# A change to a kernel

A Trainium2 kernel in raw Bass for eight cores. Each change is traced through the code before it is run; then its result is given, and at the end why.

## The reference

~~~python
import jax, jax.numpy as jnp
from jax import lax
import numpy as np
D_MODEL = 1024
BATCH = 8
SEQ = 2048
DEPTH = 4
DEC_BATCH = 8
DEC_SEQ = 64
PAST_LEN = 1024
CHUNK = 64
D_MIX = D_MODEL
D_POOL = D_MIX // 2
D_CONV = D_MIX - D_POOL
POOL_WINDOWS = (2, 4, 8, 16)
N_POOL_GROUPS = len(POOL_WINDOWS)
POOL_GROUP = D_POOL // N_POOL_GROUPS
POOL_STATE = max(POOL_WINDOWS) - 1
N_CONV_HEADS = 8
CONV_HEAD = D_CONV // N_CONV_HEADS
CONV_WIDTH = 3
D_FF = ((8 * D_MODEL // 3 + 127) // 128) * 128
D_IN = D_POOL + 3 * D_CONV
EPS = 1e-6
kernel_name = "hybrid_pool_shortconv_streaming_encoder_step"
def rmsnorm(x, g):
    xf = x.astype(jnp.float32)
    y = xf * lax.rsqrt(jnp.mean(xf * xf, axis=-1, keepdims=True) + EPS)
    return (y * g.astype(jnp.float32)).astype(x.dtype)
def head_rmsnorm(x, n_heads, g):
    b, t, c = x.shape
    xf = x.astype(jnp.float32).reshape(b, t, n_heads, c // n_heads)
    y = xf * lax.rsqrt(jnp.mean(xf * xf, axis=-1, keepdims=True) + EPS)
    return (y.reshape(b, t, c) * g.astype(jnp.float32)).astype(x.dtype)
def causal_dwconv(x, buf, w):
    t = x.shape[1]
    xp = jnp.concatenate([buf.astype(x.dtype), x], axis=1)
    y = sum(w[k] * xp[:, k:k + t] for k in range(CONV_WIDTH))
    return y, xp[:, -(CONV_WIDTH - 1):]
def multiscale_pool(v, buf, offset):
    b, t, c = v.shape
    L = POOL_STATE
    xp = jnp.concatenate([buf.astype(v.dtype), v], axis=1)
    cs = jnp.cumsum(xp.astype(jnp.float32), axis=1)
    cs0 = jnp.concatenate([jnp.zeros((b, 1, c), jnp.float32), cs], axis=1)
    pos = offset + jnp.arange(t)
    means = []
    for gi, w in enumerate(POOL_WINDOWS):
        sl = slice(gi * POOL_GROUP, (gi + 1) * POOL_GROUP)
        s = cs0[:, L + 1:L + 1 + t, sl] - cs0[:, L + 1 - w:L + 1 - w + t, sl]
        cnt = jnp.minimum(pos + 1, w).astype(jnp.float32)[None, :, None]
        means.append(s / cnt)
    mean = jnp.concatenate(means, axis=-1)
    out = (mean - v.astype(jnp.float32)).astype(v.dtype)
    return out, xp[:, -L:]
def layer(x, pool_buf, conv_buf, ffn_buf, offset, w_in, pool_mix, pool_scale, conv_w,
          g_pool_out, g_conv_out, w_out, g_pre_mix, g_post_mix, g_pre_ffn, g_post_ffn,
          w_up, ffn_conv_w, w_down):
    b, t, _ = x.shape
    h = rmsnorm(x, g_pre_mix)
    z = h @ w_in
    v = z[..., :D_POOL]
    gb = z[..., D_POOL:D_POOL + D_CONV]
    gc = z[..., D_POOL + D_CONV:D_POOL + 2 * D_CONV]
    u = z[..., D_POOL + 2 * D_CONV:]
    pooled, new_pool = multiscale_pool(v, pool_buf, offset)
    ya = jnp.einsum('btgc,gcd->btgd', pooled.reshape(b, t, N_POOL_GROUPS, POOL_GROUP),
                    pool_mix).reshape(b, t, D_POOL) * pool_scale
    conv_out, new_conv = causal_dwconv(gc * u, conv_buf, conv_w)
    yb = gb * conv_out
    mix = jnp.concatenate([head_rmsnorm(ya, N_POOL_GROUPS, g_pool_out),
                           head_rmsnorm(yb, N_CONV_HEADS, g_conv_out)], axis=-1) @ w_out
    x = x + rmsnorm(mix, g_post_mix)
    h = rmsnorm(x, g_pre_ffn)
    up, new_ffn = causal_dwconv(h @ w_up, ffn_buf, ffn_conv_w)
    f = (jax.nn.silu(up[..., :D_FF]) * up[..., D_FF:]) @ w_down
    x = x + rmsnorm(f, g_post_ffn)
    return x, new_pool, new_conv, new_ffn
def setup_inputs(seed: int = 0) -> dict:
    key = jax.random.key(seed)
    ks = jax.random.split(key, 24)
    f32 = jnp.float32
    def nrm(k, shape, scale):
        return jax.random.normal(k, shape, f32) * scale
    def gain(k, shape):
        return 1.0 + 0.02 * jax.random.normal(k, shape, f32)
    return {
        "x_prompt": nrm(ks[0], (BATCH, SEQ, D_MODEL), 1.0),
        "x_sample": nrm(ks[1], (DEC_BATCH, DEC_SEQ, D_MODEL), 1.0),
        "state_pool": nrm(ks[2], (DEPTH, DEC_BATCH, POOL_STATE, D_POOL), 1.0),
        "state_conv": nrm(ks[3], (DEPTH, DEC_BATCH, CONV_WIDTH - 1, D_CONV), 1.0),
        "state_ffn_conv": nrm(ks[4], (DEPTH, DEC_BATCH, CONV_WIDTH - 1, 2 * D_FF), 1.0),
        "w_in": nrm(ks[5], (DEPTH, D_MODEL, D_IN), D_MODEL ** -0.5),
        "pool_mix": nrm(ks[6], (DEPTH, N_POOL_GROUPS, POOL_GROUP, POOL_GROUP), POOL_GROUP ** -0.5),
        "pool_scale": gain(ks[7], (DEPTH, D_POOL)),
        "conv_w": nrm(ks[8], (DEPTH, CONV_WIDTH, D_CONV), CONV_WIDTH ** -0.5),
        "g_pool_out": gain(ks[9], (DEPTH, D_POOL)),
        "g_conv_out": gain(ks[10], (DEPTH, D_CONV)),
        "w_out": nrm(ks[11], (DEPTH, D_MIX, D_MODEL), D_MIX ** -0.5),
        "g_pre_mix": gain(ks[12], (DEPTH, D_MODEL)),
        "g_post_mix": gain(ks[13], (DEPTH, D_MODEL)),
        "g_pre_ffn": gain(ks[14], (DEPTH, D_MODEL)),
        "g_post_ffn": gain(ks[15], (DEPTH, D_MODEL)),
        "w_up": nrm(ks[16], (DEPTH, D_MODEL, 2 * D_FF), D_MODEL ** -0.5),
        "ffn_conv_w": nrm(ks[17], (DEPTH, CONV_WIDTH, 2 * D_FF), CONV_WIDTH ** -0.5),
        "w_down": nrm(ks[18], (DEPTH, D_FF, D_MODEL), D_FF ** -0.5),
        "g_final": gain(ks[19], (D_MODEL,)),
    }
def reference(x_prompt, x_sample, state_pool, state_conv, state_ffn_conv, w_in, pool_mix,
              pool_scale, conv_w, g_pool_out, g_conv_out, w_out, g_pre_mix, g_post_mix,
              g_pre_ffn, g_post_ffn, w_up, ffn_conv_w, w_down, g_final):
    bp = x_prompt.shape[0]
    dt = x_prompt.dtype
    xp, xs = x_prompt, x_sample
    pool_p, conv_p, ffn_p, pool_s, conv_s, ffn_s = [], [], [], [], [], []
    for l in range(DEPTH):
        weights = (w_in[l], pool_mix[l], pool_scale[l], conv_w[l], g_pool_out[l], g_conv_out[l],
                   w_out[l], g_pre_mix[l], g_post_mix[l], g_pre_ffn[l], g_post_ffn[l],
                   w_up[l], ffn_conv_w[l], w_down[l])
        xp, a, c, f = layer(xp,
                            jnp.zeros((bp, POOL_STATE, D_POOL), dt),
                            jnp.zeros((bp, CONV_WIDTH - 1, D_CONV), dt),
                            jnp.zeros((bp, CONV_WIDTH - 1, 2 * D_FF), dt),
                            0, *weights)
        pool_p.append(a); conv_p.append(c); ffn_p.append(f)
        xs, a, c, f = layer(xs, state_pool[l], state_conv[l], state_ffn_conv[l],
                            PAST_LEN, *weights)
        pool_s.append(a); conv_s.append(c); ffn_s.append(f)
    y_prompt = rmsnorm(xp, g_final)
    y_sample = rmsnorm(xs, g_final)
    return (y_prompt, y_sample,
            jnp.stack(pool_p), jnp.stack(conv_p), jnp.stack(ffn_p),
            jnp.stack(pool_s), jnp.stack(conv_s), jnp.stack(ffn_s))
~~~

## The kernel

This version passes the check below. Parts that the changes do not touch are left out, as marked.

~~~python
import numpy as np
from contextlib import ExitStack
import concourse.bass as bass
import concourse.mybir as mybir
from concourse.bass_utils import run_bass_kernel_spmd
F32 = mybir.dt.float32
BF16 = mybir.dt.bfloat16
ALU = mybir.AluOpType
AF = mybir.ActivationFunctionType
PE, ACT, DVE, POOL, SP = "pe", "act", "dve", "pool", "sp"
COMPUTE = (PE, ACT, DVE, POOL)
ENGINES = (PE, ACT, DVE, POOL, SP)
NCORES = 8
L = 4
D = 1024
KT = 8
DFF = 2816
NPAIR = 22
SEQ = 2048
DSEQ = 64
EPS = 1e-6
UNIT = 2048
# ... lines 23 to 28 stand in the diff
PBANK = 512
H0 = 32
NB0 = 1152
PR1 = 896
S1 = 912
NB1 = 976
class Buf:
    def __init__(self, name, t, width, psum=False):
        self.name = name
        self.t = t
        self.width = width
        self.recs = []
        self.psum = psum
# ... lines 42 to 45 left out
        self.eng = eng
# ... lines 47 to 49 left out
        self.kind = kind
        self.cost = cost
        self.group = group
        self.after = after
# ... lines 54 to 61 left out
class Item:
    __slots__ = ("eng", "ops", "cost", "prio", "succ", "need", "ready", "kind", "idx")
    def __init__(self, eng, kind, prio):
        self.eng = eng
        self.ops = []
        self.cost = 0.0
        self.prio = prio
        self.succ = []
        self.need = 0
        self.ready = 0.0
        self.kind = kind
        self.idx = 0
# ... lines 74 to 79 stand in the diff
        self.group = None
        self.ngroup = 0
    def begin(self):
        self.ngroup += 1
        self.group = self.ngroup
    def end(self):
        self.group = None
    def op(self, eng, fn, reads=(), writes=(), dma=False, cost=0.1, kind=None, after=()):
# ... lines 88 to 95 left out
        wr = [(b,) + span(b, lo, hi) for (b, lo, hi) in writes]
        for (b, lo, hi) in rd:
# ... lines 98 to 100 left out
        for (b, lo, hi) in wr:
# ... lines 102 to 104 left out
        for (b, lo, hi) in wr:
            b.recs = [r for r in b.recs if not (lo <= r[0] and r[1] <= hi)]
            b.recs.append((lo, hi, "w", o))
        for (b, lo, hi) in rd:
# ... lines 109 to 112 left out
    def schedule(self):
# ... lines 114 to 125 left out
        for it in items:
            pre = {}
            for o in it.ops:
                for d in o.deps:
                    pre[of[d.seq].idx] = True
                for d in o.after:
                    pre[of[d.seq].idx] = True
            pre.pop(it.idx, None)
            it.need = len(pre)
            for k in pre:
                items[k].succ.append(it)
# ... lines 137 to 143 stand in the diff
        cand = {}
# ... lines 145 to 152 stand in the diff
                    if it.kind == "w" and len(recent) >= 2:
                        s = max(s, recent[-2] - 1.5)
                    c = it.cost
                    if e == ACT and it.kind in ("silu", "root") and it.kind != table:
                        c += 1.4
                    if best is None or s + (0.02 if e == PE else 0.5 * c) < b_start:
                        best, b_start = it, s
# ... lines 160 to 162 left out
            it, s = cand[e]
            queue[e].remove(it)
            streams[e] += it.ops
            left -= 1
            stale.add(e)
            if it.ops[0].is_dma:
# ... lines 169 to 189 stand in the diff
                if e == ACT and it.kind in ("silu", "root"):
                    if it.kind != table:
                        c += 1.4
                    table = it.kind
                free[e] = s + c
                done = s + c
                lat = self.LAT[e]
# ... lines 197 to 203 stand in the diff
    def resolve(self):
        hist = {e: [] for e in (ACT, POOL, SP)}
        for e in ENGINES:
            for k, o in enumerate(self.streams[e]):
                o.pos = k
# ... lines 209 to 216 left out
        for e in ENGINES:
            for o in self.streams[e]:
                last = {}
                for d in o.deps:
                    if d.is_dma:
                        o.waits.append(d)
# ... lines 223 to 226 left out
                for d in last.values():
                    assert d.eng != e or d.pos < o.pos
                    d.signal = True
                    o.waits.append(d)
                if o.dma_prev is not None:
                    o.waits.append(o.dma_prev)
# ... lines 233 to 238 left out
    def emit(self, sems):
        tl = sems["tl"]
        dsem = sems["dma"]
        def run_stream(e, h):
            waited = {}
            for o in self.streams[e]:
                need = {}
                for d in o.waits:
                    if d.is_dma:
                        key = ("dma", d.eng, d.dma_sem)
                        val = d.dma_val
                        sem = dsem[d.eng][d.dma_sem]
                    else:
                        key = ("tl", d.eng)
                        val = d.count
                        sem = tl[d.eng]
# ... lines 255 to 263 left out
                if o.is_dma:
                    ins.then_inc(dsem[o.eng][o.dma_sem], 16)
                elif o.signal:
                    ins.then_inc(tl[o.eng], 1)
# ... lines 268 to 274 left out
class V:
    def __init__(self, b, off, n, dt, p=128):
        self.b = b
        self.off = off
        self.n = n
        self.dt = dt
        self.p = p
        if dt == F32:
            assert off + n <= b.width, (b.name, off, n, b.width)
            self.base = b.t[0:p, off:off + n]
        else:
            assert n % 2 == 0 and off + n // 2 <= b.width, (b.name, off, n, b.width)
            self.base = b.t[0:p, off:off + n // 2].bitcast(BF16)
    def ap(self, lo, hi):
        assert 0 <= lo < hi <= self.n, (self.b.name, lo, hi, self.n)
        return self.base[:, lo:hi]
    def r(self, lo, hi):
        assert 0 <= lo < hi <= self.n, (self.b.name, lo, hi, self.n)
        if self.dt == F32:
            return (self.b, self.off + lo, self.off + hi)
        return (self.b, self.off + lo // 2, self.off + (hi + 1) // 2)
    def rows(self, p):
        return self if p == self.p else V(self.b, self.off, self.n, self.dt, p)
def _fm(vec):
    return np.ascontiguousarray(vec.reshape(-1, 128).T)
def _unit(w, cols):
    k = w.shape[0] // 128
    u = w[:, cols].reshape(k, 128, len(cols)).transpose(1, 0, 2)
# ... lines 303 to 309 stand in the diff
    tab += [("d", i) for i in range(NPAIR // 2)]
    return tab
def pack_weights(w_in, w_out, w_up, w_down):
    tab = unit_table()
    out = np.empty((L, len(tab), 128, UNIT), np.float32)
    r = lambda base, j: np.arange(base + 128 * j, base + 128 * j + 128)
    for l in range(L):
        for q, (kind, i) in enumerate(tab):
# ... lines 318 to 339 left out
def build_nc():
    nc = bass.Bass("TRN2", target_bir_lowering=False)
    tab = unit_table()
    NU = len(tab)
    xp_d = nc.dram_tensor("xp", [SEQ, D], F32, kind="ExternalInput").ap()
    xs_d = nc.dram_tensor("xs", [DSEQ, D], F32, kind="ExternalInput").ap()
    stp_d = nc.dram_tensor("stp", [128, L * 4 * 15], F32, kind="ExternalInput").ap()
    stc_d = nc.dram_tensor("stc", [128, L * 4 * 2], F32, kind="ExternalInput").ap()
    stf_d = nc.dram_tensor("stf", [128, L * 44 * 4], F32, kind="ExternalInput").ap()
    vec_d = nc.dram_tensor("vecs", [128, NV], F32, kind="ExternalInput").ap()
    gain_d = nc.dram_tensor("gains", [L * 4 + 1, D], F32, kind="ExternalInput").ap()
    wts_d = nc.dram_tensor("wts", [L, NU, 128, UNIT], F32, kind="ExternalInput").ap()
    pm_d = nc.dram_tensor("pm", [L, 128, 512], F32, kind="ExternalInput").ap()
    yp_d = nc.dram_tensor("yp", [SEQ, D], F32, kind="ExternalOutput").ap()
    ys_d = nc.dram_tensor("ys", [DSEQ, D], F32, kind="ExternalOutput").ap()
# ... lines 355 to 357 left out
    G_PREM, G_POSTM, G_PREF, G_POSTF, G_FIN = 0, 1, 2, 3, 4 * L
    HW = H0 + NB0
    es = ExitStack()
    with es:
        def sbuf(name, n32):
            t = es.enter_context(nc.sbuf_tensor("sb_" + name, [128, n32], F32))
            return Buf(name, t, n32)
# ... lines 365 to 369 left out
        b_vec = sbuf("vec", NV)
        b_stp = sbuf("stp", L * 4 * 15)
        b_stc = sbuf("stc", L * 4 * 2)
        b_cv = sbuf("cv", L * 4 * 15)
        b_cc = sbuf("cc", L * 4 * 2)
# ... lines 375 to 380 stand in the diff
        R_N = 4 * NB0 + NPAIR * NB0 // 2
        b_r = sbuf("r", R_N)
        pst = es.enter_context(nc.psum_tensor("psum_all", [128, 8 * PBANK], F32))
        b_ps = Buf("ps", pst, 8 * PBANK, psum=True)
        sems = {"tl": {e: es.enter_context(nc.semaphore("tl_" + e)) for e in COMPUTE},
                "dma": {e: [es.enter_context(nc.semaphore("d_%s_%d" % (e, i))) for i in range(8)]
                        for e in (ACT, POOL, SP)}}
        P = Prog()
        xv = [V(b_x, i * D, D, F32) for i in range(9)]
        hv = [V(b_h, kt * HW // 2, HW, BF16) for kt in range(KT)]
        h3 = b_h.t[:, :].bitcast(BF16).rearrange("p (k c) -> p k c", k=KT)
        wslot = [V(b_w, s * UNIT // 2, UNIT, BF16) for s in range(NSLOT)]
        gv = {"post": V(b_g, 0, D, F32), "pre": V(b_g, D, D, F32), "tmp": V(b_tp, D, D, F32)}
        vec = V(b_vec, 0, NV, F32)
# ... lines 395 to 401 stand in the diff
        tmp = [V(b_tp, i * D, D, F32) for i in range(2)]
        junk = [V(b_tp, i * D, D, BF16) for i in range(2)]
        hst = [V(b_hs, i * 512, D, BF16) for i in range(2)]
        o = 0
        def take(n, cnt, dt=F32):
            nonlocal o
            w = n if dt == F32 else n // 2
            vs = [V(b_r, o + i * w, n, dt) for i in range(cnt)]
# ... lines 410 to 424 left out
        cat = [V(b_r, cat_off + kt * NB0 // 2, NB0, BF16) for kt in range(KT)]
        o = 0
        fa = take(NB0, 4)
        actv = take(NB0, NPAIR, BF16)
        assert o <= R_N, o
        def vcol(l, off):
            c = l * NV_L + off
# ... lines 432 to 445 stand in the diff
        def act_op(out_ap, out_rs, in_ap, in_rs, func, n, psum, scale=None, bias=None, accum=None, kind=None):
            kw = {}
            reads, writes = list(in_rs), list(out_rs)
            if scale is not None:
                if isinstance(scale, tuple):
                    kw["scale"] = scale[0]
                    reads.append(scale[1])
                else:
                    kw["scale"] = scale
            if bias is not None:
                kw["bias"] = bias[0]
                reads.append(bias[1])
            if accum is not None:
                kw["accum_out"] = accum[0]
                writes.append(accum[1])
            after = ()
            if kind is not None:
                after = order["root" if kind == "silu" else "silu"][-1:]
            ob = P.op(ACT, lambda h: h.activation(out=out_ap, in_=in_ap, func=func, **kw), reads=reads, writes=writes,
                      cost=t_act(n, psum, bias is not None or isinstance(scale, tuple)) + (0.19 if accum else 0.0),
                      kind=kind, after=after)
            if kind is not None:
                order[kind].append(ob)
        def act(out, in_, func, **kw):
            (ov, olo, ohi), (iv, ilo, ihi) = out, in_
            act_op(ov.ap(olo, ohi), [ov.r(olo, ohi)], iv.ap(ilo, ihi), [iv.r(ilo, ihi)], func, ihi - ilo, iv.b.psum, **kw)
        def tt(eng, out, in0, in1, op):
            (ov, olo, ohi), (av, alo, ahi), (bv, blo, bhi) = out, in0, in1
            oa, aa, ba = ov.ap(olo, ohi), av.ap(alo, ahi), bv.ap(blo, bhi)
            P.op(eng, lambda h: h.tensor_tensor(oa, aa, ba, op),
                 reads=[av.r(alo, ahi), bv.r(blo, bhi)], writes=[ov.r(olo, ohi)],
                 cost=t_dve(ohi - olo) if eng == DVE else t_pool(ohi - olo))
        def stt_op(oa, ors, aa, ars, scalar, ba, brs, op0, op1, n):
            reads = list(ars) + list(brs)
            if isinstance(scalar, tuple):
                sc = scalar[0]
                reads.append(scalar[1])
# ... lines 483 to 489 stand in the diff
                   bv.ap(blo, bhi), [bv.r(blo, bhi)], op0, op1, ohi - olo)
        def ts(out, in0, scalar, op):
            (ov, olo, ohi), (av, alo, ahi) = out, in0
            oa, aa = ov.ap(olo, ohi), av.ap(alo, ahi)
            sc, sr = scalar
            P.op(DVE, lambda h: h.tensor_scalar(oa, aa, sc, None, op), reads=[av.r(alo, ahi), sr],
                 writes=[ov.r(olo, ohi)], cost=0.12 + 0.0006 * (ohi - olo))
        def copy(eng, out_ap, out_r, in_ap, in_r):
            if eng == ACT:
                act_op(out_ap, [out_r], in_ap, [in_r], AF.Copy, 4, True)
            else:
                P.op(eng, lambda h: h.tensor_copy(out_ap, in_ap), reads=[in_r], writes=[out_r],
                     cost=0.3 if eng == POOL else 0.09)
        def vcopy(eng, out, in_):
            (ov, olo, ohi), (iv, ilo, ihi) = out, in_
            copy(eng, ov.ap(olo, ohi), ov.r(olo, ohi), iv.ap(ilo, ihi), iv.r(ilo, ihi))
        def memset(eng, out, val):
# ... lines 507 to 515 stand in the diff
                ring[0] += 1
            s = ring[0]
            ring[0] += n
            return [(s + i) % 8 for i in range(n)]
        memset(DVE, (ones128, 0, 128), 1.0 / 128)
        memset(DVE, (onesblk, 0, 128), 0.0)
        oa = onesblk.base[0:64, 0:64]
        P.op(DVE, lambda h: h.memset(oa, 1.0 / 64), writes=[onesblk.r(0, 128)])
# ... lines 524 to 541 stand in the diff
                done_upto = min(wstate["live"]) if wstate["live"] else wstate["used"]
                if q - NSLOT >= done_upto or (limit is not None and limit <= 0):
# ... lines 544 to 550 stand in the diff
        def next_unit(kind):
            q = wstate["used"]
            wstate["used"] += 1
            (_, ui) = wseq[q]
            assert tab[ui][0] == kind, (tab[ui], kind)
            wstate["live"].add(q)
            if wstate["issued"] <= q:
                issue_weights()
            assert wstate["issued"] > q
            return wslot[q % NSLOT], q
        def release(q):
            wstate["live"].discard(q)
            issue_weights()
        ss_ctr = [0]
        def ss_col(p):
            c = ss_ctr[0] % 32
# ... lines 567 to 606 stand in the diff
        def tiles_of(bi):
            ts_ = []
# ... lines 609 to 658 stand in the diff
                def z_mm(c, bank, j, ui, half):
                    ws = zu[j][ui][0]
                    a, n = H0 + c["a"], c["n"]
                    P.begin()
                    for kt in range(KT):
# ... lines 664 to 668 left out
                def z_part(j, ci, i):
# ... lines 670 to 697 left out
                    for k in range(j + 1):
# ... lines 699 to 701 left out
                        else:
                            ext = w - 2 * sh
                            dst = Tk[k]
                            tt(POOL, (dst, 16 - ext, 16 + n), (cur, off - ext, off + n),
                               (cur, off - ext - sh, off + n - sh), ALU.add)
# ... lines 707 to 712 stand in the diff
                    bu = zbank(0)
                    z_mm(c, bu, j, 1, 0)
                    tt(DVE, (cu, 2, 2 + n), (bu, 0, n), (gc, 0, n), ALU.mult)
# ... lines 716 to 729 stand in the diff
                        e = 2 + (n if bi == 0 else PR1 - a)
                        copy(POOL, b_cc.t[:, o2:o2 + 2], (b_cc, o2, o2 + 2), cu.ap(e - 2, e), cu.r(e - 2, e))
                        if samp:
                            e = 16 + n
                            copy(POOL, b_stp.t[:, o15:o15 + 15], (b_stp, o15, o15 + 15), v.ap(e - 15, e),
                                 v.r(e - 15, e))
# ... lines 736 to 776 stand in the diff
                            a, p = t["a"], t["p"]
                            P.begin()
                            for kt in (2 * ui, 2 * ui + 1):
                                for hf in range(2):
                                    c0_ = (kt % 2) * D + hf * 512
                                    mm((banks[2 * pk + hf], 0, 512), (lhs[kt], a, a + p), (ws, c0_, c0_ + 512),
                                       kt == 0, kt == nk - 1)
                            P.end()
# ... lines 785 to 795 stand in the diff
                    P.op(DVE, lambda h, o_=hc_ap, i_=hs_ap: h.tensor_copy(o_, i_),
                         reads=[hv[kt].r(H0 + NB0 - 2, H0 + NB0) for kt in range(KT)],
                         writes=[(b_hc, l * KT, l * KT + KT)])
                else:
                    hc_ap = b_hc.t[:, l * KT:l * KT + KT].bitcast(BF16).rearrange("p (k c) -> p k c", c=2)
                    hd_ap = h3[:, :, H0 - 2:H0]
                    P.op(DVE, lambda h, o_=hd_ap, i_=hc_ap: h.tensor_copy(o_, i_),
# ... lines 803 to 809 stand in the diff
                    for kt in range(KT):
                        mm((bank, lo, lo + n), (ws, kt * 256 + t_ * 128, kt * 256 + t_ * 128 + 128),
                           (hv[kt], H0 + a, H0 + a + n), kt == 0, kt == KT - 1)
                    P.end()
                def conv(dst, pieces, jt, state, tail):
# ... lines 815 to 867 left out
                def u_full(i, ws):
                    fs = []
                    for t_ in range(2):
# ... lines 871 to 886 left out
                        else:
                            ks = take_banks(2, True)
                            base = ks[0] * PBANK
                            u_mm(ws, t_, banks[ks[0]], 0, -2, 512)
                            u_mm(ws, t_, banks[ks[1]], 0, 510, NB1 - 510)
# ... lines 892 to 905 stand in the diff
                if last_layer and bi == 1:
                    dma(SP, offn_d, b_uo.t[:, :], reads=[(b_uo, 0, b_uo.width)])
                    for (bp_, bs_, dd) in ((b_cv, b_stp, opool_d), (b_cc, b_stc, oconv_d)):
                        for s, bb in enumerate((bp_, bs_)):
                            dma(SP, dd[s], bb.t[:, :], reads=[(bb, 0, bb.width)])
                boundary = last_layer and bi == 0
                if boundary:
                    load_gain("tmp", G_PREM)
                du = [next_unit("d") for _ in range(NPAIR // 2)]
                waiting = []
                groups = [[t] for t in tiles[:-NLAST]] + [tiles[-NLAST:]]
# ... lines 917 to 934 stand in the diff
        P.resolve()
        run = P.emit(sems)
        with nc.Block() as block:
            @block.sync
            def _(h):
                run(SP, h)
            @block.scalar
            def _(h):
# ... lines 943 to 997 left out
~~~

## The check

Each version is built for the chip and then run in the instruction-level simulator with its race detector on. The run must end, and the outputs must be finite and agree with the reference within bounds. A version can fail by a data race, a semaphore race, a deadlock, NaN or inf, wrong values, a read of memory that it has not written, or a refusal by the build. The simulator fills memory that was never written with NaN and refuses most reads of bytes that still belong to an earlier tile.

## Change 1, to the kernel above

~~~diff
--- before.py
+++ after.py
@@ -23,6 +23,8 @@
 NSLOT = 14
 NLEAD = 3
 NLAST = 2
+EARLY = (0, 2)
+ZORDER = (3, 2, 1, 0)
 V_PSCALE, V_GPOOL, V_GCONV, V_CW, V_FW = 0, 4, 8, 12, 24
 NV_L = 156
 NV = L * NV_L
@@ -74,6 +76,7 @@
 class Prog:
     DMA_RING = 8
     LOOK = {PE: 24, ACT: 48, DVE: 48, POOL: 40, SP: 24}
+    PE_SLACK = 1.0
     LAT = {PE: 0.25, ACT: 0.12, DVE: 0.10, POOL: 0.12, SP: 0.0}
     def __init__(self):
         self.ops = []
@@ -137,7 +140,7 @@
         queue = {e: [it for it in items if it.eng == e] for e in ENGINES}
         free = {e: 0.0 for e in ENGINES}
         table = "none"
-        link = {"w": 0.0, "t": 0.0, "d": 0.0}
+        link = 0.0
         streams = {e: [] for e in ENGINES}
         recent = []
         left = len(items)
@@ -145,8 +148,12 @@
         stale = set(ENGINES)
         while left:
             for e in stale:
-                best, b_start = None, 0.0
+                best, b_start, held = None, 0.0, False
                 for it in queue[e][:self.LOOK[e]]:
+                    if it.kind == "f":
+                        if held:
+                            continue
+                        held = True
                     if it.need:
                         continue
                     s = max(free[e], it.ready)
@@ -169,21 +176,16 @@
                 free[e] = s + (0.62 if e == POOL else 0.15)
                 k = it.kind
                 if k == "w":
-                    b = max(s + 1.6, link["w"])
-                    link["w"] = b + 3.2
-                    done = b + 4.2
+                    link = max(s + 1.6, link) + 3.1
+                    done = link + 1.3
                     recent.append(done)
                     stale.add(POOL)
                 elif k == "t":
-                    b = max(s + 1.0, link["t"])
-                    dur = 2.6 if link["w"] > b else 1.5
-                    link["t"] = b + dur
-                    done = b + dur + 0.9
+                    link = max(s + 0.8, link) + 1.5
+                    done = link + 0.8
                 else:
-                    b = max(s + 1.4, link["d"])
-                    dur = it.cost * (1.7 if link["w"] > b else 1.0)
-                    link["d"] = b + dur
-                    done = b + dur + 1.2
+                    link = max(s + 1.4, link) + it.cost
+                    done = link + 1.2
                 lat = 0.08
             else:
                 c = it.cost + (0.0 if e == PE else 0.04)
@@ -197,7 +199,8 @@
             for t in it.succ:
                 t.need -= 1
                 own = t.eng == e and not it.ops[0].is_dma
-                t.ready = max(t.ready, done + ((0.0 if e == PE else 0.06) if own else lat))
+                slack = self.PE_SLACK if t.eng == PE and t.kind == "mix" and not own else 0.0
+                t.ready = max(t.ready, done + slack + ((0.0 if e == PE else 0.06) if own else lat))
                 if t.need == 0:
                     stale.add(t.eng)
         self.streams = streams
@@ -303,7 +306,7 @@
     return u.reshape(128, k * len(cols))
 def unit_table():
     tab = []
-    for j in range(4):
+    for j in ZORDER:
         tab += [("z", 2 * j), ("z", 2 * j + 1)]
     tab += [("o", i) for i in range(4)]
     tab += [("u", i) for i in range(NPAIR)]
@@ -375,6 +378,7 @@
         b_uo = sbuf("uo", L * 44 * 4)
         b_hc = sbuf("hc", L * KT)
         b_cst = sbuf("cst", 128 + 1 + 64 + 3)
+        b_id = sbuf("id", 64)
         b_ss = sbuf("ss", 32)
         b_tp = sbuf("tp", 2 * D)
         b_hs = sbuf("hs", 2 * 512)
@@ -395,7 +399,9 @@
         pmbuf = V(b_pm, 0, 512, BF16)
         ones128 = V(b_cst, 0, 128, BF16)
         onesblk = V(b_cst, 64, 128, BF16)
+        ident = V(b_id, 0, 128, BF16)
         epsv = V(b_cst, 128, 1, F32)
+        halfv = V(b_cst, 193, 1, F32)
         invc = [V(b_cst, 129 + 16 * g, 16, F32) for g in range(4)]
         banks = [V(b_ps, k * PBANK, PBANK, F32) for k in range(8)]
         bankpair = [V(b_ps, k * 2 * PBANK, 2 * PBANK, F32) for k in range(4)]
@@ -432,14 +438,15 @@
             return vec.ap(c, c + 1), vec.r(c, c + 1)
         def t_act(n, psum, ptr):
             return (0.165 if psum else 0.205) + 0.00084 * n + (0.1 if ptr else 0.0)
-        def t_dve(n):
-            return 0.08 + 0.05 * (n > 64) + 0.00113 * n
+        def t_dve(n, near=False):
+            return 0.15 if n <= 64 else (0.17 + 0.00163 * n if near else 0.17 + 0.00109 * n)
         def t_pool(n):
             return 0.2 if n <= 32 else 0.1 + 0.0023 * n
+        mixing = [False]
         def mm(out, lhsT, rhs, start, stop):
             (ov, olo, ohi), (lv, llo, lhi), (rv, rlo, rhi) = out, lhsT, rhs
             oa, la, ra = ov.rows(lhi - llo).ap(olo, ohi), lv.ap(llo, lhi), rv.ap(rlo, rhi)
-            P.op(PE, lambda h: h.matmul(oa, la, ra, start=start, stop=stop),
+            P.op(PE, lambda h: h.matmul(oa, la, ra, start=start, stop=stop), kind="mix" if mixing[0] else None,
                  reads=[lv.r(llo, lhi), rv.r(rlo, rhi)], writes=[ov.r(olo, ohi)],
                  cost=max(0.07, ((ohi - olo) / 2.4 + 2.5) / 1000))
         order = {"silu": [], "root": []}
@@ -483,7 +490,7 @@
             else:
                 sc = scalar
             P.op(DVE, lambda h: h.scalar_tensor_tensor(oa, aa, sc, ba, op0, op1), reads=reads, writes=list(ors),
-                 cost=t_dve(n))
+                 cost=t_dve(n, n <= 512 and not ars[0][0].psum))
         def stt(out, in0, scalar, in1, op0, op1):
             (ov, olo, ohi), (av, alo, ahi), (bv, blo, bhi) = out, in0, in1
             stt_op(ov.ap(olo, ohi), [ov.r(olo, ohi)], av.ap(alo, ahi), [av.r(alo, ahi)], scalar,
@@ -507,9 +514,9 @@
             (ov, olo, ohi) = out
             oa = ov.ap(olo, ohi)
             P.op(eng, lambda h: h.memset(oa, val), writes=[ov.r(olo, ohi)], cost=0.12)
-        def dma(eng, out_ap, in_ap, reads=(), writes=(), cost=2.0, kind="d"):
+        def dma(eng, out_ap, in_ap, reads=(), writes=(), cost=2.0, kind="d", after=()):
             P.op(eng, lambda h: h.dma_start(out=out_ap, in_=in_ap), reads=list(reads), writes=list(writes), dma=True,
-                 cost=cost, kind=kind)
+                 cost=cost, kind=kind, after=after)
         ring = [0]
         def take_banks(n, even=False):
             if even and ring[0] % 2:
@@ -524,18 +531,26 @@
         ob = onesblk.base[64:128, 64:128]
         P.op(DVE, lambda h: h.memset(ob, 1.0 / 64), writes=[onesblk.r(0, 128)])
         memset(DVE, (epsv, 0, 1), EPS)
+        memset(DVE, (halfv, 0, 1), -0.5)
         for g in range(4):
             w = 2 << g
             memset(DVE, (invc[g], 0, 16), 1.0)
             for t in range(min(w - 1, 16)):
                 memset(DVE, (invc[g], t, t + 1), float(w) / (t + 1))
+        memset(DVE, (ident, 0, 128), 1.0)
+        ida = ident.ap(0, 128)
+        P.op(POOL, lambda h: h.affine_select(ida, ida, [[1, 128]], ALU.is_equal, 0.0, base=0, channel_multiplier=-1),
+             reads=[ident.r(0, 128)], writes=[ident.r(0, 128)], cost=0.6)
         hz = h3[:, :, H0 - 2:H0]
         P.op(DVE, lambda h: h.memset(hz, 0.0), writes=[hv[kt].r(H0 - 2, H0) for kt in range(KT)])
-        def load_gain(slot, row):
+        def load_gain(slot, row, kind="d"):
             g = gv[slot]
-            dma(SP, g.ap(0, D), gain_d[row:row + 1, :].broadcast_to([128, D]), writes=[g.r(0, D)], cost=2.0)
+            dma(SP, g.ap(0, D), gain_d[row:row + 1, :].broadcast_to([128, D]), writes=[g.r(0, D)], cost=1.8,
+                kind=kind, after=turned)
         wseq = [(l, ui) for blk in range(2) for l in range(L) for ui in range(NU)]
         wstate = {"issued": 0, "used": 0, "live": set()}
+        turned = []
+        wgate = {}
         def issue_weights(limit=None):
             while wstate["issued"] < len(wseq):
                 q = wstate["issued"]
@@ -544,7 +559,7 @@
                     break
                 (l, ui) = wseq[q]
                 sv = wslot[q % NSLOT]
-                dma(POOL, sv.ap(0, UNIT), wts_d[l, ui], writes=[sv.r(0, UNIT)], kind="w")
+                dma(POOL, sv.ap(0, UNIT), wts_d[l, ui], reads=wgate.pop(q, ()), writes=[sv.r(0, UNIT)], kind="w" if q >= NSLOT else "f", cost=3.1, after=turned)
                 wstate["issued"] += 1
                 if limit is not None:
                     limit -= 1
@@ -567,40 +582,68 @@
             ss_ctr[0] += 1
             v = V(b_ss, c, 1, F32, p)
             return v.ap(0, 1), v.r(0, 1), v
-        def rstd_tok(src, p, jk):
+        def rstd_tok(src, p, used, eng=ACT):
             a1, r1, v1 = ss_col(p)
-            act((jk.rows(p), 0, D), src, AF.Square, accum=(a1, r1))
+            (sv, slo, shi) = src
+            if isinstance(used, V):
+                oj, rj, sj = used.rows(p).ap(0, D), [used.r(0, D)], sv.ap(slo, shi)
+            else:
+                (vs, lo) = used
+                w0, st = vs[0].off, vs[1].off - vs[0].off
+                oj = vs[0].b.t[0:p, w0:w0 + 8 * st].bitcast(BF16).rearrange("p (k c) -> p k c", k=8)[:, :, lo:lo + 128]
+                rj = [v.r(lo, lo + 128) for v in vs[:8]]
+                sj = sv.ap(slo, shi).rearrange("p (k c) -> p k c", k=8)
+            act_op(oj, rj, sj, [sv.r(slo, shi)], AF.Square, D, sv.b.psum, scale=1.0 / 32, accum=(a1, r1))
             a2, r2, v2 = ss_col(p)
+            if eng == POOL:
+                tt(POOL, (v2, 0, 1), (v1, 0, 1), (epsv.rows(p), 0, 1), ALU.add)
+                tt(POOL, (v2, 0, 1), (v2, 0, 1), (halfv.rows(p), 0, 1), ALU.pow)
+                return (a2, r2)
             ev = epsv.rows(p)
-            act((v2, 0, 1), (v1, 0, 1), AF.Ln, scale=1.0 / D, bias=(ev.ap(0, 1), ev.r(0, 1)), kind="root")
+            act((v2, 0, 1), (v1, 0, 1), AF.Ln, bias=(ev.ap(0, 1), ev.r(0, 1)), kind="root")
             act((v2, 0, 1), (v2, 0, 1), AF.Exp, scale=-0.5, kind="root")
             return (a2, r2)
         hst_ctr = [0]
-        def pre_tile(t, gslot):
+        def pre_tile(t, gslot, used, eng=ACT, pair=None):
             p = t["p"]
             x = xv[t["x"]].rows(p)
-            rs = rstd_tok((x, 0, D), p, junk[t["k"]])
-            hb = hst[hst_ctr[0] % 2].rows(p)
+            k = hst_ctr[0] % 2
             hst_ctr[0] += 1
+            hb = hst[k].rows(p)
+            rs = rstd_tok((x, 0, D), p, used, eng)
             stt((hb, 0, D), (x, 0, D), rs, (gv[gslot].rows(p), 0, D), ALU.mult, ALU.mult)
             a = H0 + t["a"]
-            src, dst = hb.ap(0, D), h3[:, :, a:a + p]
-            P.op(SP, lambda h: h.dma_start_transpose(out=dst, in_=src), reads=[hb.r(0, D)],
-                 writes=[hv[kt].r(a, a + p) for kt in range(KT)], dma=True, kind="t")
-        def final_tile(t, gslot, dst):
+            dst, wr = h3[:, :, a:a + p], [hv[kt].r(a, a + p) for kt in range(KT)]
+            if pair is not None:
+                mixing[0] = True
+                P.begin()
+                for kt in range(KT):
+                    mm((pair[kt // 4], kt % 4 * 128, kt % 4 * 128 + p), (hb, kt * 128, kt * 128 + 128), (ident.rows(p), 0, p),
+                       True, True)
+                P.end()
+                mixing[0] = False
+                o = pair[0].off
+                src = pst[:, o:o + 2 * PBANK].rearrange("p (k c) -> p k c", k=KT)[:, :, 0:p]
+                act_op(dst, wr, src, [(b_ps, o, o + 2 * PBANK)], AF.Copy, KT * p, True)
+                return
+            src = hb.ap(0, D)
+            turned.append(P.op(SP, lambda h: h.dma_start_transpose(out=dst, in_=src), reads=[hb.r(0, D)],
+                               writes=wr, dma=True, kind="t"))
+            del turned[:-1]
+        def final_tile(t, gslot, dst, used):
             p = t["p"]
             x = xv[t["x"]].rows(p)
-            rs = rstd_tok((x, 0, D), p, junk[t["k"]])
+            rs = rstd_tok((x, 0, D), p, used)
             stt((x, 0, D), (x, 0, D), rs, (gv[gslot].rows(p), 0, D), ALU.mult, ALU.mult)
             dma(SP, dst, x.ap(0, D), reads=[x.r(0, D)], cost=1.5)
         tmp_ctr = [0]
-        def post_tile(t, pk, add_eng, ntmp=2):
+        def post_tile(t, pk, used, add_eng, ntmp=2):
             p = t["p"]
             f = bankpair[pk].rows(p)
-            t["k"] = tmp_ctr[0] % ntmp
+            k = tmp_ctr[0] % ntmp
             tmp_ctr[0] += 1
-            rs = rstd_tok((f, 0, D), p, junk[t["k"]])
-            tv = tmp[t["k"]].rows(p)
+            rs = rstd_tok((f, 0, D), p, used)
+            tv = tmp[k].rows(p)
             stt((tv, 0, D), (f, 0, D), rs, (gv["post"].rows(p), 0, D), ALU.mult, ALU.mult)
             x = xv[t["x"]].rows(p)
             tt(add_eng, (x, 0, D), (x, 0, D), (tv, 0, D), ALU.add)
@@ -609,50 +652,60 @@
             n, t0 = (NB0, 0) if bi == 0 else (PR1, NB0)
             for i in range(n // 128):
                 a = t0 + 128 * i
-                ts_.append(dict(x=i, a=128 * i, p=128, k=i % 2, src=xp_d[a:a + 128, :], dst=yp_d[a:a + 128, :]))
+                ts_.append(dict(x=i, a=128 * i, p=128, src=xp_d[a:a + 128, :], dst=yp_d[a:a + 128, :]))
             if bi == 1:
-                ts_.append(dict(x=7, a=S1, p=64, k=0, src=xs_d[:, :], dst=ys_d[:, :]))
+                ts_.append(dict(x=7, a=S1, p=64, src=xs_d[:, :], dst=ys_d[:, :]))
             return ts_
-        def load_x(t):
+        def load_x(t, gate=(), kind="f"):
             x = xv[t["x"]].rows(t["p"])
-            dma(SP, x.ap(0, D), t["src"], writes=[x.r(0, D)], cost=1.6)
+            dma(SP, x.ap(0, D), t["src"], reads=gate, writes=[x.r(0, D)], cost=1.6, kind=kind)
         btiles = [tiles_of(0), tiles_of(1)]
-        load_x(btiles[0][0])
-        load_gain("pre", G_PREM)
+        first = btiles[0]
+        def xr(i):
+            return xv[i].r(0, 1)
+        def sr(i):
+            return wslot[i].r(0, 2)
+        load_x(first[0])
+        load_gain("pre", G_PREM, "f")
+        load_x(first[1])
+        load_x(first[2])
+        wgate.update({0: (xr(first[1]["x"]),), 4: (xr(first[4]["x"]),), 6: (xr(first[7]["x"]),)})
         issue_weights(2)
-        for t in btiles[0][1:3]:
+        dma(POOL, pmbuf.ap(0, 512), pm_d[0], writes=[pmbuf.r(0, 512)], cost=0.8, kind="f")
+        issue_weights(2)
+        dma(SP, vec.ap(0, NV), vec_d, writes=[vec.r(0, NV)], cost=1.0, kind="f")
+        load_x(first[3], (sr(2),))
+        for t in first[4:6]:
             load_x(t)
-        dma(POOL, pmbuf.ap(0, 512), pm_d[0], writes=[pmbuf.r(0, 512)], cost=0.8)
-        dma(SP, vec.ap(0, NV), vec_d, writes=[vec.r(0, NV)], cost=1.0)
+        issue_weights(2)
+        load_x(first[6], (sr(4),))
+        for t in first[7:]:
+            load_x(t)
+        for bb, dd in ((b_stp, stp_d), (b_stc, stc_d), (b_uo, stf_d)):
+            dma(SP, bb.t[:, :], dd, writes=[(bb, 0, bb.width)], cost=1.0, kind="f")
         v3 = b_vec.t[:, :].rearrange("p (l c) -> p l c", l=L)
         sg, sp_ = v3[:, :, V_GPOOL:V_GPOOL + 4], v3[:, :, V_PSCALE:V_PSCALE + 4]
-        for t in btiles[0][:3]:
-            pre_tile(t, "pre")
+        for i, t in enumerate(first[:3]):
+            pre_tile(t, "pre", junk[i % 2], ACT, [banks[2 * i], banks[2 * i + 1]])
         P.op(DVE, lambda h: h.tensor_tensor(sg, sg, sp_, ALU.mult), reads=[vec.r(0, NV)], writes=[vec.r(0, NV)])
-        late_pre = []
-        def first_loads():
-            issue_weights()
-            for t in btiles[0][3:]:
-                load_x(t)
-            for bb, dd in ((b_stp, stp_d), (b_stc, stc_d), (b_uo, stf_d)):
-                dma(SP, bb.t[:, :], dd, writes=[(bb, 0, bb.width)], cost=1.0)
-        late_pre += [(t, "pre") for t in btiles[0][3:]]
+        late_pre = [(t, "pre", True) for t in first[3:]]
         CH = [[dict(a=0, n=384), dict(a=384, n=384), dict(a=768, n=384)],
               [dict(a=0, n=512), dict(a=512, n=464)]]
-        started = False
         for bi in range(2):
             tiles = btiles[bi]
             chunks = CH[bi]
             nb = NB0 if bi == 0 else NB1
             for l in range(L):
                 last_layer = l == L - 1
-                zu = [[next_unit("z"), next_unit("z")] for j in range(4)]
+                zu = {j: [next_unit("z"), next_unit("z")] for j in ZORDER}
+                ou = [next_unit("o") for _ in range(4)]
                 if ring[0] % 2:
                     ring[0] += 1
                 zr = [(ring[0] + i) % 8 for i in range(8)]
                 zc = [0, 0, 0]
-                def zbank(kind, zr=zr, zc=zc):
-                    base, n = ((0, 4), (4, 2), (6, 2))[kind]
+                zlay = [((0, 4), (4, 2), (6, 2))]
+                def zbank(kind, zr=zr, zc=zc, zlay=zlay):
+                    base, n = zlay[0][kind]
                     k = zr[base + zc[kind] % n]
                     zc[kind] += 1
                     return banks[k]
@@ -707,6 +760,7 @@
                             cur, off = dst, 16
                     if bi == 0 and ci == 0:
                         tt(POOL, (tf, 0, 16), (tf, 0, 16), (invc[j], 0, 16), ALU.mult)
+                    stt((po, 0, n), (tf, 0, n), 1.0 / w, (v, 16, 16 + n), ALU.mult, ALU.subtract)
                     bg = zbank(0)
                     z_mm(c, bg, j, 0, 1)
                     act((gc, 0, n), (bg, 0, n), AF.Copy)
@@ -716,14 +770,13 @@
                     if samp:
                         q = 2 + S1 - 2 - a
                         copy(DVE, cu.ap(q, q + 2), cu.r(q, q + 2), b_stc.t[:, o2:o2 + 2], (b_stc, o2, o2 + 2))
-                    ts((cav, 0, n), (cu, 2, 2 + n), vcol(l, V_CW + 8 + j), ALU.mult)
+                    act((cav, 0, n), (cu, 2, 2 + n), AF.Copy, scale=vcol(l, V_CW + 8 + j))
                     bb = zbank(0)
                     z_mm(c, bb, j, 1, 1)
                     for k, sh in ((1, 1), (0, 2)):
                         stt((cav, 0, n), (cu, 2 - sh, 2 - sh + n), vcol(l, V_CW + 4 * k + j), (cav, 0, n),
                             ALU.mult, ALU.add)
                     tt(DVE, (cav, 0, n), (bb, 0, n), (cav, 0, n), ALU.mult)
-                    stt((po, 0, n), (tf, 0, n), 1.0 / w, (v, 16, 16 + n), ALU.mult, ALU.subtract)
                     if lastc:
                         e = 16 + (n if bi == 0 else PR1 - a)
                         copy(POOL, b_cv.t[:, o15:o15 + 15], (b_cv, o15, o15 + 15), v.ap(e - 15, e), v.r(e - 15, e))
@@ -736,41 +789,27 @@
                             e = 2 + n
                             copy(POOL, b_stc.t[:, o2:o2 + 2], (b_stc, o2, o2 + 2), cu.ap(e - 2, e), cu.r(e - 2, e))
                     bp = zbank(1)
+                    mixing[0] = True
                     mm((bp, 0, n), (pmbuf, j * 128, j * 128 + 128), (po, 0, n), True, True)
+                    mixing[0] = False
                     act((sp, 0, n), (bp, 0, n), AF.Square, scale=vcol(l, V_PSCALE + j))
                     act((sc, 0, n), (cav, 0, n), AF.Square)
                     b1 = zbank(2)
+                    mixing[0] = True
                     mm((b1, 0, n), (onesblk, 0, 128), (sc, 0, n), True, True)
+                    mixing[0] = False
                     act((rc, 0, n), (b1, 0, n), AF.Ln, bias=eps_b(), kind="root")
                     act((rc, 0, n), (rc, 0, n), AF.Exp, scale=-0.5, kind="root")
                     stt((cat[4 + j], a, a + n), (cav, 0, n), vcol(l, V_GCONV + j), (rc, 0, n), ALU.mult, ALU.mult)
                     b2 = zbank(2)
+                    mixing[0] = True
                     mm((b2, 0, n), (ones128, 0, 128), (sp, 0, n), True, True)
+                    mixing[0] = False
                     act((rp, 0, n), (b2, 0, n), AF.Ln, bias=eps_b(), kind="root")
                     act((rp, 0, n), (rp, 0, n), AF.Exp, scale=-0.5, kind="root")
                     stt((cat[j], a, a + n), (bp, 0, n), vcol(l, V_GPOOL + j), (rp, 0, n), ALU.mult, ALU.mult)
-                i = 0
-                for ci in range(len(chunks)):
-                    for j in range(4):
-                        z_part(j, ci, i)
-                        i += 1
-                        if not started:
-                            started = True
-                            first_loads()
-                        for _ in range(2):
-                            if late_pre:
-                                t, gs = late_pre.pop(0)
-                                pre_tile(t, gs)
-                        if ci == len(chunks) - 1:
-                            for (_, q) in zu[j]:
-                                release(q)
-                    if ci == 0:
-                        assert not late_pre
-                        load_gain("post", 4 * l + G_POSTM)
-                        load_gain("pre", 4 * l + G_PREF)
-                ring[0] = zr[0]
-                def tile_mm(ts_, lhs, nk, units, relq=None):
-                    pks = [take_banks(2, True)[0] // 2 for _ in ts_]
+                def tile_mm(ts_, lhs, nk, units, relq=None, pk=None):
+                    pks = [pk if pk is not None else take_banks(2, True)[0] // 2 for _ in ts_]
                     for ui in range(nk // 2):
                         ws, q = units[ui]
                         for t, pk in zip(ts_, pks):
@@ -785,11 +824,38 @@
                         if relq:
                             release(q)
                     return pks
-                ou = [next_unit("o") for _ in range(4)]
-                for ti, t in enumerate(tiles):
-                    pk, = tile_mm([t], cat, KT, ou, ti == len(tiles) - 1)
-                    post_tile(t, pk, POOL)
-                    pre_tile(t, "pre")
+                todo = list(tiles)
+                def out_tile(pk=None):
+                    t = todo.pop(0)
+                    pk, = tile_mm([t], cat, KT, ou, pk=pk)
+                    post_tile(t, pk, (cat, t["a"]), DVE if len(todo) < 2 else POOL)
+                    pre_tile(t, "pre", (cat, t["a"]), POOL)
+                i = 0
+                for ci in range(len(chunks)):
+                    lastc = ci == len(chunks) - 1
+                    if lastc:
+                        zlay[0] = ((0, 4), (4, 1), (5, 1))
+                    for nj, j in enumerate(ZORDER):
+                        z_part(j, ci, i)
+                        i += 1
+                        for _ in range(2):
+                            if late_pre:
+                                t, gs, te = late_pre.pop(0)
+                                pre_tile(t, gs, junk[len(late_pre) % 2 if te else 0], ACT, [zbank(0), zbank(0)] if te else None)
+                        if lastc:
+                            for (_, q) in zu[j]:
+                                release(q)
+                            if nj >= EARLY[bi]:
+                                out_tile(zr[6] // 2)
+                    if ci == 0:
+                        assert not late_pre
+                        load_gain("post", 4 * l + G_POSTM, "d" if bi or l else "f")
+                        load_gain("pre", 4 * l + G_PREF)
+                ring[0] = zr[0]
+                while todo:
+                    out_tile()
+                for (_, q) in ou:
+                    release(q)
                 if bi == 0:
                     hc_ap = b_hc.t[:, l * KT:l * KT + KT].bitcast(BF16).rearrange("p (k c) -> p k c", c=2)
                     hs_ap = h3[:, :, H0 + NB0 - 2:H0 + NB0]
@@ -803,7 +869,7 @@
                          reads=[(b_hc, l * KT, l * KT + KT)],
                          writes=[hv[kt].r(H0 - 2, H0) for kt in range(KT)])
                 if l + 1 < L or bi == 0:
-                    dma(POOL, pmbuf.ap(0, 512), pm_d[(l + 1) % L], writes=[pmbuf.r(0, 512)], cost=0.8)
+                    dma(POOL, pmbuf.ap(0, 512), pm_d[(l + 1) % L], writes=[pmbuf.r(0, 512)], cost=0.8, after=turned)
                 load_gain("post", 4 * l + G_POSTF)
                 def u_mm(ws, t_, bank, lo, a, n):
                     P.begin()
@@ -892,14 +958,15 @@
                             conv(f, [(0, 1, NB1, base)], jt, base + S1, base + PR1 - 78)
                         fs.append(f)
                     gate(i, fs[0], fs[1], 0, nb)
-                lead = [next_unit("u") for _ in range(NLEAD)]
+                nlead = NLEAD + bi
+                lead = [next_unit("u") for _ in range(nlead)]
                 for ci in range(len(ubound)):
-                    for i in range(NLEAD):
+                    for i in range(nlead):
                         u_lead(i, lead[i][0], ci)
                         if ci == len(ubound) - 1:
                             release(lead[i][1])
                 load_gain("pre", (4 * (l + 1) + G_PREM) if not last_layer else G_FIN)
-                for i in range(NLEAD, NPAIR):
+                for i in range(nlead, NPAIR):
                     ws, wq = next_unit("u")
                     u_full(i, ws)
                     release(wq)
@@ -917,18 +984,18 @@
                 for gi, grp in enumerate(groups):
                     pks = tile_mm(grp, actv, NPAIR, du, gi == len(groups) - 1)
                     for t, pk in zip(grp, pks):
-                        post_tile(t, pk, DVE, ntmp=1 if boundary else 2)
+                        post_tile(t, pk, (actv, t["a"]), DVE, ntmp=1 if boundary else 2)
                         if not last_layer:
-                            pre_tile(t, "pre")
+                            pre_tile(t, "pre", (actv, t["a"]))
                             continue
-                        final_tile(t, "pre", t["dst"])
+                        final_tile(t, "pre", t["dst"], (actv, t["a"]))
                         if boundary and t["x"] < len(btiles[1]):
-                            load_x(btiles[1][t["x"]])
-                            waiting.append((dict(btiles[1][t["x"]], k=0), "tmp"))
+                            load_x(btiles[1][t["x"]], kind="d")
+                            waiting.append((btiles[1][t["x"]], "tmp"))
                             if len(waiting) > 2:
-                                pre_tile(*waiting.pop(0))
+                                pre_tile(*waiting.pop(0), junk[0])
                 if boundary:
-                    late_pre += waiting
+                    late_pre += [(t, gs, False) for (t, gs) in waiting]
                     hz1 = h3[:, :, H0 + PR1:H0 + S1]
         assert wstate["used"] == len(wseq), (wstate, len(wseq))
         P.schedule()
~~~

### Trace

1. Hunks in order.
- Constants: `EARLY`, `ZORDER`.
- Scheduler: one `link`, kind "f" with `held`, `PE_SLACK`.
- `unit_table`: z units follow `ZORDER`.
- Buffers: `b_id` (64 words), `ident`, `halfv` at `b_cst` column 193.
- Helpers: costs, `mixing`, `after` on `dma`, `turned`, `wgate`.
- `rstd_tok`: junk output goes into consumed `cat`/`actv` columns; scale 1/32; POOL `pow` path.
- `pre_tile`: PE transpose into a bank pair.
- Start loads: gated and reordered.
- Layer: `ou` taken early, `zlay` for the last chunk, output tiles run early on banks `zr[6..7]`, `po` computed earlier, `cav` moved to ACT.
- FFN: `nlead = NLEAD + bi`; down tiles get the new junk argument.

2. Space. Per partition in bytes: r 17280 words = 69120; x 36864; h 18944; w 57344; g 8192; vec 2496; stp+stc+cv+cc 2176; pm 1024; uo 2816; hc 128; cst 784; id 256; ss 128; tp 8192; hs 4096. The sum is 212560. The x, h, w, g and pm sizes come from their views, because their declarations are left out. 224 KiB less 16 KiB is about 208 KiB (about 212,800 bytes), so about 250 bytes remain. It fits, narrowly.

3. `halfv` is column 193. `invc[3]` ends at 129+48+16 = 193 and the buffer width is 196, so there is no overlap. `memset(DVE, (halfv, 0, 1), -0.5)` writes it before any use.

4. Scheduler progress. Can `held` block for ever? It skips only "f" items behind an earlier "f" in the same queue. The earliest unscheduled item overall is first in its queue and depends only on earlier ones, so it is always eligible. This holds if every `after` names an earlier op.

5. That condition needs a look. `after=turned` passes a list that is later changed in place by `turned.append(...)` and `del turned[:-1]`. The constructor has `self.after = after`, and `schedule` reads `for d in o.after`. If the object arrives uncopied, the first gain and weight loads would depend on the program's last transpose, and no order would exist. The lines of `op` that build the record are left out, so a copy such as `tuple(after)` can be neither confirmed nor excluded. The printed lines leave this open; it is the main risk.

6. Gates. `wgate` 0 reads tile 1, already loaded. q=2,3 are issued before `load_x(first[3], (sr(2),))`. q=4 is gated by tile 4, loaded just before. Tile 6 is gated by slot 4. q=6 is gated by tile 7 and is issued only from `next_unit`, after all loads. Every gate looks backward, and the DMA semaphore wait follows from `if d.is_dma: o.waits.append(d)`.

7. Weight slots. z plus o makes 12 live units of 14. At layer start q0..q0+11 satisfy `q - NSLOT < done_upto`. z units are released in `ZORDER`, which is q order; o units are released after the `while todo` loop; u lead is 4 at most and d is 11. The dict comprehension takes ("z",6),("z",7) for j=3, matching the table, and `pack_weights` follows the same table. No assertion trips.

8. Early output tiles, block 0. The last chunk covers 768..1151. After nj=0,1,2,3, tiles at 0, 128, 256, 384 run; they need `cat` columns below 512, finished by chunks 0 and 1. Their `pre_tile` writes h columns H0+0..H0+511, while the last chunk's `z_mm` reads from H0+768. Block 1: nj=2,3 run tiles 0 and 1, columns below 256, with chunk 0 covering 512. Both gains load at the end of ci=0, before these uses.

9. Banks in the last chunk. Kind 0 uses zr[0..3], kind 1 zr[4], kind 2 zr[5], and output uses pair `zr[6] // 2`. `ring[0]` is made even, so that pair is exactly zr[6], zr[7]. With one bank for kind 2, the `b2` matmul is recorded after the Ln read of `b1`; the record tracking orders them. In `tile_mm`, `pks` is complete before the loop rebinds `pk`.

10. PE transpose. Out is hb[:, 128 columns].T times `ident`: 128 rows by p. Four matmuls with start=True share a bank in disjoint columns. The Trainium skill's PSUM page says such a start clears bits, not data, and nothing accumulates here. Are the two banks adjacent, as `pst[:, o:o + 2 * PBANK]` needs? The four `z_mm` operands (0,0),(0,1),(1,0),(1,1) take four kind-0 banks per part; the first call is in left-out lines. Then tiles take zr[0,1] and zr[2,3], and the counter is again a multiple of four. Startup uses banks 0 to 5. Adjacent in all cases.

11. `ident`: memset to 1, then `affine_select` keeps i-p == 0 and fills 0 elsewhere, giving the diagonal. The POOL operand is in SBUF and both writes are tracked.

12. `rstd_tok`. Square of x/32 summed is x² over 1024, so Ln takes only the eps bias. The POOL path is (v+eps)^-0.5, the same number. The skill does not say whether POOL `pow` is legal for `tensor_tensor`; both operands are [p,1] fp32 in SBUF. The junk view is 8*576 words, k stride 1152 bf16, columns lo..lo+127; for the sample tile 912+128 = 1040, below 1152. Those columns have been consumed by that tile's matmuls, and the next tile's columns start at or past its end: 768+128 = 896 against 912. In the last pair both tiles' matmuls are recorded first. Nothing live is overwritten.

13. Boundary. Gain "tmp" lies in words D..2D of `b_tp`; `ntmp=1` keeps tmp[0], and waiting tiles use junk[0], which is in the first half. Two waiting tiles (6 and 7) remain and are popped in ci=0, whose chunk reads columns 0..511 only; h is ready for chunk 1. `junk[... if te else 0]` keeps the gain intact.

14. z arithmetic. `po` now comes right after the count correction of `tf`, with the same inputs. Its storage is in the left-out `take` lines, so aliasing with `gc` or `cu` cannot be checked. `cav` from ACT Copy with a per-partition scale is the product `ts` gave; the scalar engine page allows a [128,1] pointer scale. The halo buffers' indexing is left out too.

15. Weighing. No printed line yields a certain fault. The riskiest new access is the junk write over `cat` during the z phase; `rj = [v.r(lo, lo + 128) for v in vs[:8]]` declares it, and the tile's matmuls precede it. Open points are the aliasing of `turned` (a cyclic schedule if uncopied), `pow` on POOL and the narrow space. The forecast is a pass.

Verdict before the run: it passes the check (chance of passing: 77 in 100).

### Result

The version passed the check. It also gave the right result on a Trainium2 chip.

## Why change 1 passed

A near version gave wrong values:

~~~text
output 0 (8, 2048, 1024): relative error 2.509e-01 (under 2e-2 is asked for); farthest at (6, 1957, 234): 2.87192702293396 for -2.3999228477478027
output 1 (8, 64, 1024): relative error 9.979e-01 (under 2e-2 is asked for); farthest at (6, 42, 354): -3.0363032817840576 for 2.217595100402832
output 2 (4, 8, 15, 512): relative error 8.438e-01 (under 2e-2 is asked for); farthest at (3, 6, 5, 499): -3.3895339965820312 for 1.6487510204315186
output 3 (4, 8, 2, 512): relative error 1.093e+00 (under 2e-2 is asked for); farthest at (3, 7, 1, 294): 8.039669036865234 for 0.35673266649246216
[cut]
~~~

From that version to this one:

~~~diff
--- before.py
+++ after.py
@@ -842,5 +842,5 @@
                             if late_pre:
                                 t, gs, te = late_pre.pop(0)
-                                pre_tile(t, gs, junk[len(late_pre) % 2], ACT, [zbank(0), zbank(0)] if te else None)
+                                pre_tile(t, gs, junk[len(late_pre) % 2 if te else 0], ACT, [zbank(0), zbank(0)] if te else None)
                         if lastc:
                             for (_, q) in zu[j]:
~~~

The tightest place is the prompt-to-block-1 boundary. `gv["tmp"]` is `V(b_tp, D, D, F32)`, words 1024 to 2047 of `b_tp`. `junk[1]` is `V(b_tp, i * D, D, BF16)` with i = 1, words 1024 to 1535 of the same buffer. In `pre_tile` the Square of `rstd_tok` writes the junk before `stt` reads the gain. Both accesses are declared, so they are ordered: a wrong junk gives finite wrong values, not a race.

Block 1 has eight tiles. `if len(waiting) > 2` pops six, so tiles 6 and 7 reach `late_pre` with "tmp" and `te` False. In the near version the first pop leaves length 1 and selects `junk[1]`. Squares replace the gains of channels 0 to 511, for tile 6 and then for tile 7 as well. `if te else 0` sends both to `junk[0]`, words 0 to 511. The start tiles may use `junk[1]`, since their gain is "pre" in `b_g` and "tmp" is not yet loaded.

The message fits. Tile 6 is prompt rows 1920 to 2047, holding the farthest row 1957; 128 bad rows of 2048 give about sqrt(1/16) = 0.25, against 0.2509. Tile 7 is the whole sample output, 0.998. Outputs 2 and 3, the prompt states, come from the last prompt rows. Before the change `dict(btiles[1][t["x"]], k=0)` gave the same protection.

The deciding rule comes from the code.

The trace in hindsight. The forecast was right. Step 13 decided it: "waiting tiles use junk[0]", and `junk[... if te else 0]` "keeps the gain intact". Recounted: 212560 bytes with about 250 left, column 193, 12 live weight units of 14, four early tiles in block 0 and two in block 1, and two waiting tiles.

Step 15 ranked the write over `cat` as riskiest; the near version shows the gain in `b_tp` was as close. The pass settles the doubts of step 5 (`turned`), step 12 (`pow` on Pool) and step 14 (storage of `po`); the chip result supports them too. Step 10 rested on a left-out `zbank(0)` call, step 2 on sizes inferred from views, and step 14 on left-out `take` lines.

To carry over. When a change selects scratch by a counter, list for every caller what else lives in each slot at that moment; a gain parked in one half of a scratch buffer must outlast the Square that runs before the gain is read.
